# A change to a kernel

A Trainium2 kernel in raw Bass. Each change is traced through the code before it is run; then its result is given, and at the end why.

## The inputs

From the reference program:

~~~python
D_MODEL = 1024
BATCH = 1
SEQ = 1024
DEPTH = 2
GRID_W = 64
CTX_LEN = 256
N_MIXERS = 2
D_RNN = 1024
RG_HEADS = 8
RG_BLOCK = D_RNN // RG_HEADS
RG_CONV = 4
RG_C = 8.0
POOL_WINDOWS = (2, 4, 8, 16)
N_POOL_GROUPS = len(POOL_WINDOWS)
POOL_GROUP = D_MODEL // N_POOL_GROUPS
D_FF = 3 * D_MODEL
FFN_CONV = 3
N_MOD = 6
N_RG_LAYERS = (DEPTH + 1) // 2
N_POOL_LAYERS = DEPTH // 2
EPS = 1e-6
kernel_name = "hybrid_rglru_pool_dit_trunk"
_drawn_inputs = setup_inputs
def setup_inputs(seed: int = 0) -> dict:
    key = jax.random.key(seed)
    ks = iter(jax.random.split(key, 32))
    f32 = jnp.float32
    def nrm(shape, scale):
        return jax.random.normal(next(ks), shape, f32) * scale
    a0 = jax.random.uniform(next(ks), (N_RG_LAYERS, 2, D_RNN), f32, 0.9, 0.999)
    return {
        "x": nrm((BATCH, SEQ, D_MODEL), 1.0),
        "c": nrm((BATCH, D_MODEL), 1.0),
        "ctx": nrm((BATCH, CTX_LEN, D_MODEL), 1.0),
        "c_ctx": nrm((D_MODEL,), 1.0),
        "ada_w": nrm((DEPTH, D_MODEL, N_MOD * D_MODEL), 0.5 * D_MODEL ** -0.5),
        "ada_b": nrm((DEPTH, N_MOD * D_MODEL), 0.01),
        "norm_pre_mix": 1.0 + nrm((DEPTH, D_MODEL), 0.05),
        "norm_post_mix": 1.0 + nrm((DEPTH, D_MODEL), 0.05),
        "norm_pre_ffn": 1.0 + nrm((DEPTH, D_MODEL), 0.05),
        "norm_post_ffn": 1.0 + nrm((DEPTH, D_MODEL), 0.05),
        "rg_w_in": nrm((N_RG_LAYERS, D_MODEL, 2 * D_RNN), D_MODEL ** -0.5),
        "rg_conv_w": nrm((N_RG_LAYERS, RG_CONV, D_RNN), RG_CONV ** -0.5),
        "rg_conv_b": nrm((N_RG_LAYERS, D_RNN), 0.01),
        "rg_gate_a_w": nrm((N_RG_LAYERS, 2, RG_HEADS, RG_BLOCK, RG_BLOCK), RG_BLOCK ** -0.5),
        "rg_gate_a_b": nrm((N_RG_LAYERS, 2, D_RNN), 0.01),
        "rg_gate_x_w": nrm((N_RG_LAYERS, 2, RG_HEADS, RG_BLOCK, RG_BLOCK), RG_BLOCK ** -0.5),
        "rg_gate_x_b": nrm((N_RG_LAYERS, 2, D_RNN), 0.01),
        "rg_lambda": jnp.log(a0) - jnp.log1p(-a0),
        "rg_w_out": nrm((N_RG_LAYERS, D_RNN, D_MODEL), D_RNN ** -0.5),
        "pool_w": nrm((N_POOL_LAYERS, N_POOL_GROUPS, POOL_GROUP, POOL_GROUP), POOL_GROUP ** -0.5),
        "pool_b": nrm((N_POOL_LAYERS, D_MODEL), 0.01),
        "pool_scale": 1.0 + nrm((N_POOL_LAYERS, D_MODEL), 0.1),
        "ffn_w_up": nrm((DEPTH, D_MODEL, 2 * D_FF), D_MODEL ** -0.5),
        "ffn_conv_w": nrm((DEPTH, FFN_CONV, D_FF), FFN_CONV ** -0.5),
        "ffn_conv_b": nrm((DEPTH, D_FF), 0.01),
        "ffn_w_down": nrm((DEPTH, D_FF, D_MODEL), D_FF ** -0.5),
    }
def setup_inputs(seed=0):
    import zlib
    import numpy as np
    out = dict(_drawn_inputs(seed))
    spreads = {}
    factors = {'ctx': 4.244,
     'norm_post_mix': 2.679,
     'norm_post_ffn': 2.917,
     'rg_conv_b': 6.093,
     'rg_gate_a_b': 39.289,
     'rg_gate_x_b': 23.543,
     'pool_b': 8.0,
     'ffn_conv_b': 8.0}
    for name, (base, spread) in spreads.items():
        noise = np.random.default_rng([zlib.crc32(name.encode()), seed]).standard_normal(out[name].shape)
        drawn = base * np.exp(spread * noise) if base else spread * noise
        out[name] = __import__('jax').numpy.asarray(drawn.astype(out[name].dtype))
    for name, factor in factors.items():
        out[name] = (out[name] * factor).astype(out[name].dtype)
    return out
~~~

## The kernel

This version passes the check below. Parts that the changes do not touch are left out, as marked.

~~~python
from contextlib import ExitStack
import concourse.bass as bass
from concourse import mybir
P = 128
D = 1024
T = 1024
NC_ = 256
KT = D // P
HF = 512
NH = 8
FJ = 3 * D // P
GW = 64
GR = T // GW
WINDOWS = (2, 4, 8, 16)
# ... lines 15 to 26 left out
BAND_AT = [0]
# ... lines 28 to 38 left out
def build_trunk(nc, xT, ctxT, params, ada, wA, wB, wC, gatew, poolw, poolcnt, ident_in, outT):
    with ExitStack() as top:
        def sb(name, shape, dt=F32, scope=top):
            return scope.enter_context(nc.sbuf_tensor(name, shape, dt))
        def sem(name):
            return top.enter_context(nc.semaphore(name))
# ... lines 45 to 57 left out
        raw = {"A": rawA, "B": sb("rawB", [P, D]), "C": rawC}
        W_hi = {s: sb(f"W{s}_hi", [P, D], F32R) for s in "ABC"}
        W_lo = {"A": sb("WA_lo", [P, D], F32R), "B": sb("WB_lo", [P, D], F32R), "C": WC_lo}
        S = [sb("S0", [P, T]), S1]
# ... lines 62 to 70 left out
        ident = sb("ident", [P, P])
# ... lines 72 to 75 left out
        rms_c = sb("rms_c", [P, 2])
        rstd_c = sb("rstd_c", [P, 2])
# ... lines 78 to 81 left out
        ada_first, ctx_x, ctx_sq, diag_c = overlay(
            ("ada_first", [P, ADA0, D]), ("ctx_x", [P, KT, NC_]), ("ctx_sq", [P, KT, NC_]), ("diag_c", [P, 2, P]))
        rec, u, RA0, Hc_hi, Hc_lo, RA1, IB0, IB1, TH0, TH1, gw = overlay(
# ... lines 85 to 111 left out
        OPS = {"11": (W_hi["A"], W_lo["A"], 0), "12": (W_hi["A"], W_lo["A"], HF),
# ... lines 113 to 128 left out
        def ready_at(name, t, first=False):
# ... lines 130 to 142 left out
        OUT = {"11": 2, "12": 3, "S4": 6, "S1": 7, "S2": 2, "S3": 3, "22": 2}
        ZT_hi, ZT_lo = overlay(("ZT_hi", [P, KT, T], F32R), ("ZT_lo", [P, KT, T], F32R))
        band, cnt1, edge = overlay(96, ("band", [P, BAND_AT[-1]], F32R), ("cnt1", [P, T]),
                                   ("edge", [P, len(WINDOWS), 2, GW]))
        pool_w, spare = overlay(128 + 1 / 128, ("pool_w", [P, 2, D]), ("spare", [P, 2 * D], F32R))
        cc, cnt_row = overlay(145 + 1 / 128, ("cc", [P, 3, len(WINDOWS) * KT]), ("cnt_row", [P, P]))
        cnt3, = overlay(120 + 1 / 128, ("cnt3", [P, T]))
        cnt = (raw["C"][:], cnt1[:], Ub[:, 0:T], cnt3[:])
        ps = top.enter_context(nc.psum_tensor("ps", [P, 8, 512], F32))
        AB01, AB23, AB45, AB67 = (ps[:, b:b + 2, :] for b in (0, 2, 4, 6))
        par_full, ctx_full, const_full = sem("par_full"), sem("ctx_full"), sem("const_full")
# ... lines 154 to 179 left out
        csq_made, cssq_done, crms_made = sem("ctx_sq_made"), sem("ctx_ssq_done"), sem("ctx_rms_made")
        crstd_made, cdiag_made, crb_done = sem("ctx_rstd_made"), sem("ctx_diag_made"), sem("ctx_rb_done")
        cscaled, caffine, chi, hc_ready = sem("ctx_scaled"), sem("ctx_affine"), sem("ctx_hi"), sem("ctx_h_ready")
# ... lines 183 to 196 left out
        tile_affine, band_step, band_ready = sem("tile_affine"), sem("band_step"), sem("band_ready")
        cols_full, cols_made = sem("cnt_cols_full"), sem("cnt_cols_made")
        cols_step, cols_ready = sem("cnt_cols_step"), sem("cnt_cols_ready")
        z_done, zt_hi, zt_lo = sem("z_done"), sem("zt_hi"), sem("zt_lo")
        cdiag_step, pool_evac, pool_biased = sem("cnt_diag_made"), sem("pool_evac"), sem("pool_biased")
# ... lines 202 to 204 left out
        block = top.enter_context(nc.Block())
# ... lines 206 to 214 left out
        LO_POOL = [(0, 0), (0, 1), (1, 0), (1, 1), (1, 2)]
        LO_DVE = [(0, k) for k in range(2, KT)] + [(1, k) for k in range(3, KT)]
        def gated_at(h, k):
            return H_BASE[1] + GATED.index((h, k)) + 1
# ... lines 219 to 224 stand in the diff
        def form(q, h):
            if (q, h) == (4, 0):
                return "acc"
            if q == 0:
# ... lines 229 to 232 left out
        def adds_to(q, h, chain, pairs, tree=0):
            each = {"chain": chain, "tree": pairs + tree, "late": pairs, "acc": 0, "pool": KT - 1}
            return sum(each[form(n, h)] for n in range(q))
# ... lines 236 to 241 left out
        def evens_to(q, h):
            each = {"tree": 3, "late": 2, "acc": 0, "pool": 0}
            return sum(chain_end(n, h) - 1 if form(n, h) == "chain" else each[form(n, h)] for n in range(q))
# ... lines 245 to 248 left out
        def trees_to(q, h):
            return sum(form(n, h) == "tree" for n in range(q))
# ... lines 251 to 258 left out
        def square_cols(q, h, p):
            src, at = square_slot(q, h, p)
            return src[:, at:at + HF]
# ... lines 262 to 272 left out
        def _(sp_):
# ... lines 274 to 302 left out
            sp_.dma_start(ctx_x[:], ctxT).then_inc(ctx_full, 16)
            load_first(0)
            load_first(1)
            sp_.dma_start(ident[:], ident_in).then_inc(const_full, 16)
# ... lines 307 to 354 left out
            sp_.dma_start(cnt_row[0:4 * KT], poolcnt.rearrange("g (i p) -> (g i) p", p=P)).then_inc(cols_full, 16)
# ... lines 356 to 423 left out
            for g in (1, 2, 3, 0):
                if g == 3:
                    sp_.wait_ge(d_done, 8 * FJ)
                sp_.dma_start(cnt[g], poolcnt[g:g + 1, :].to_broadcast([P, T])).then_inc(cnt_full[g], 16)
# ... lines 428 to 437 left out
        def _(pe):
            def product(s, w_cols, pieces, first=True, last=True):
                for w, part in ((W_hi[s], 0), (W_hi[s], 1), (W_lo[s], 0)):
                    for out, hi, lo in pieces:
                        mm = pe.matmul(out, w[:, w_cols:w_cols + P], (hi, lo)[part],
                                       start=first and w is W_hi[s] and part == 0,
                                       stop=last and w is W_lo[s])
                return mm
            def piece(banks, hi, lo, k, h):
                return banks[:, h], hi[:, k, hs(h)], lo[:, k, hs(h)]
            def ada_direct(out):
                pe.wait_ge(e_full, 32)
                pe.wait_ge(e1_full, 32)
                for i, tile in enumerate((E, E_first)):
                    for k in range(KT):
                        mm = pe.matmul(out[:, i:i + 1], tile[:, k], silu_c[:, k, 0:1], start=k == 0, stop=k == KT - 1)
                mm.then_inc(ada_out, 1)
            def unit(s, n, banks):
                pe.wait_ge(w_ready[s], n + 1)
                for k in range(KT):
                    mm = product(s, k * P, [piece(banks, H_hi, H_lo, k, h) for h in range(2)], k == 0, k == KT - 1)
                mm.then_inc(unit_done[s], 1)
            def first_units(h, context):
                units = (("A", ps[:, 1:3, :]), ("B", AB67))
                order = [(u, k) for k in range(KT) for u in units]
                if h:
                    order = [(u, k) for u in units for k in range(KT)]
                for (s, banks), k in order:
# ... lines 466 to 471 stand in the diff
                            pe.wait_ge(hc_ready, 1)
                            for j in range(KT):
                                mm = product(s, j * P, [(context, Hc_hi[:, j], Hc_lo[:, j])], j == 0, j == KT - 1)
                        mm.then_inc(unit_done[s], 1)
            def ada_columns(n_red, n, out):
                pe.wait_ge(red_made, n_red)
                for i in range(n):
                    mm = pe.matmul(out[:, i:i + 1], red[:, i], ones[:, 0:1], start=True, stop=True)
                mm.then_inc(ada_out, 1)
            def column_sums(q, h, src, at, first, last):
                for t in range(4):
                    mm = pe.matmul(ps[:, ssq_bank(q, h), 4 * h + t:4 * h + t + 1], src[:, at + t * P:at + t * P + P],
                                   ones[:, 0:1], start=first and t == 0, stop=last and t == 3)
                if last:
                    mm.then_inc(ssq_done[h], 1)
# ... lines 487 to 516 left out
            def add_squares(q, h, ps_):
                for p in ps_:
                    pe.wait_ge(sq_made[h], 8 * q + p + 1)
                    pe.matmul(ps[:, 5], ident[:], square_cols(q, h, p), start=p == 0, stop=p == KT - 1)\
                        .then_inc(acc_done, 1)
            def spread(q, h):
                pe.wait_ge(rstd_made[h], q + 1)
                for t in range(4):
                    mm = pe.matmul(ps[:, rb_bank(q, h), t * P:t * P + P],
                                   rstd[:, 4 * h + t:4 * h + t + 1].to_broadcast([P, P]), ident[:],
                                   start=True, stop=True)
                mm.then_inc(rb_done[h], 1)
            def norm(q, h):
                square_sums(q, h)
                spread(q, h)
# ... lines 532 to 535 left out
            def part_columns(steps, first, n, at):
                pe.wait_ge(part_step, steps)
                for i in range(n):
                    for v in range(2):
                        c = 2 * (first + i) + v
                        mm = pe.matmul(ps[:, 2, c:c + 1], ada_part[:, v, at + i], ones[:, 0:1], start=True, stop=True)
                return mm
# ... lines 543 to 547 left out
            for t in range(2):
                mm = pe.matmul(ps[:, 0, t:t + 1], diag_c[:, t], ones[:, 0:1], start=True, stop=True)
            mm.then_inc(cssq_done, 1)
            for n in range(1, 4):
                ada_tile(n)
            pe.wait_ge(cdiag_made, 1)
            pe.matmul(ps[:, 3, 0:NC_], ones[:], diag_c[:], start=True, stop=True).then_inc(crb_done, 1)
            part_columns(16, 4, 4, 0)
            square_sums(0, 0)
            pe.wait_ge(ada_first_full[2], 16)
            ada_tile(8)
            ada_tile(9)
            part_columns(32, 10, 2, 4)
# ... lines 561 to 567 stand in the diff
                    ada_columns(4 * hd, 4, ps[:, 3, 0:4])
                    pe.wait_ge(g_made, hd)
                    unit("B", hd, AB67)
                pe.wait_ge(gw_full, 16 * hd + 16)
                pe.wait_ge(u_made, hd + 1)
                for gi in range(4):
# ... lines 574 to 580 left out
                    for out, src in ((ps[:, b, 0:NC_], u[:, 0:NC_]), (ps[:, b + 1], u[:, LAT:LAT + HF]),
                                     (ps[:, b + 2], u[:, LAT + HF:TA])):
                        mm = pe.matmul(out, gw[:, gi], src, start=True, stop=True)
                    mm.then_inc(gate_done, 1)
                if not last:
# ... lines 586 to 588 left out
                    for k in range(KT):
                        pieces = [piece(ps[:, 1:3, :], H_hi, H_lo, k, h) for h in range(2)]
                        pieces.append((ps[:, 0, 0:NC_], Hc_hi[:, k], Hc_lo[:, k]))
                        mm = product(s, k * P, pieces, k == 0, k == KT - 1)
                    mm.then_inc(unit_done[s], 1)
# ... lines 594 to 605 left out
            for m in range(KT):
# ... lines 607 to 614 left out
                for k in range(KT - 1):
                    if m == 0:
                        wait_gated(0, k)
                    mm = product(s, k * P, [piece(ps[:, m:m + 1], H_hi, H_lo, k, 0)], k == 0, False)
                mm.then_inc(unit_done[s], 1)
# ... lines 620 to 624 left out
            for m in range(KT):
# ... lines 626 to 628 left out
                for k in range(KT):
# ... lines 630 to 642 left out
                    mm = product(s, k * P, [(ps[:, m % 4], H_hi[:, k, hs(1)], H_lo[:, k, hs(1)])],
                                 k == 0, k == KT - 1)
                mm.then_inc(unit_done[s], 1)
# ... lines 646 to 705 left out
            def quarter(name, t, first=False):
                hi, lo, at = OPS[name]
                right = AGAINST[name]
                pe.wait_ge(op_ready, ready_at(name, t, first))
                for k in range(KT // 2):
# ... lines 711 to 714 left out
                    for w, part in ((hi, 0), (hi, 1), (lo, 0)):
                        mm = pe.matmul(ps[:, OUT[name]], w[:, at + k * P:at + k * P + P], right[part][:, k],
                                       start=k == 0 and w is hi and part == 0,
                                       stop=k == KT // 2 - 1 and w is lo)
                mm.then_inc(op_done, 1)
# ... lines 720 to 747 left out
            def first_pair(L, h):
# ... lines 749 to 753 left out
                for (s, banks), k in order:
# ... lines 755 to 761 left out
                    if (L, h, s) == (0, 0, "A"):
# ... lines 763 to 766 left out
                        if k == 7:
                            spread(1, 1)
                    if (L, h, s, k) == (1, 0, "A", 4):
                        square_sums(5, 1)
                    if (L, h, s, k) == (1, 0, "A", 7):
                        spread(5, 1)
                    mm = product(s, k * P, [piece(banks, H_hi, H_lo, k, h)], k == 0, k == KT - 1)
                    if h == 1 and k == KT - 1:
                        mm.then_inc(extra_done if s == "C" else unit_done[s], 1)
            def ffn(L):
                first_pair(L, 0)
                if L == 0:
                    pe.wait_ge(cols_full, 16)
                    pe.matmul(ps[:, 6, 8:8 + 4 * KT], cnt_row[0:4 * KT], ident[0:4 * KT, 0:4 * KT],
# ... lines 781 to 787 left out
                for k in range(KT):
                    mm = product("A", k * P, [piece(AB67, H_hi, H_lo, k, h) for h in range(2)], k == 0, k == KT - 1)
                mm.then_inc(unit_done["A"], 1)
# ... lines 791 to 802 left out
            def z_tile(i, hook=False):
# ... lines 804 to 806 left out
                if i >= 3:
                    pe.wait_ge(zt_lo, i - 2)
                for g in range(4):
                    if hook and g == 2:
                        spread(4, 1)
                    if i % 4 == 0:
                        pe.wait_ge(tile_affine, 2 * i + 2 * g + 2)
                    for k in range(2):
                        c = (g % 2) * 512 + k * 256
                        mm = pe.matmul(ps[:, b + g // 2, (g % 2) * 256:(g % 2) * 256 + 256],
                                       Y[:, 2 * g + k, i * P:i * P + P], pool_w[:, g // 2, c:c + 256],
                                       start=k == 0, stop=k == 1)
                mm.then_inc(z_done, 1)
            def window_sums(n):
                h, mt = n // KT, BOX_TILES[n]
# ... lines 822 to 850 stand in the diff
                z_tile(i)
            square_sums(4, 1)
            z_tile(3, hook=True)
            for i in range(4, KT):
                z_tile(i)
            for n in range(2 * KT):
# ... lines 857 to 859 left out
                if n == 10:
                    spread(5, 0)
            square_sums(6, 0)
            spread(6, 0)
            ffn(1)
        @block.scalar
        def _(act):
            A = act.activation
            def round_hi(s, n):
# ... lines 869 to 871 left out
                A(W_hi[s][:], raw[s][:], ACT.Copy).then_inc(w_hi[s], 1)
            def round_down(L, j):
# ... lines 874 to 877 left out
                A(W_hi["C"][:], raw["C"][:], ACT.Copy).then_inc(w_hi["C"], 1)
            def round_op(name, L, j):
                t = step_at(L, j)
                dst, _, at = OPS[name]
                if name in ("S1", "S2", "S4"):
                    act.wait_ge(made, made_at(name, t))
                    src, src_at = So_raw, at
                else:
                    s = "A" if name[0] == "1" else "B"
                    src, src_at = raw[s], at
# ... lines 888 to 894 left out
                A(dst[:, at:at + HF], src[:, src_at:src_at + HF], ACT.Copy).then_inc(op_hi, 1)
# ... lines 896 to 916 left out
            def fill_h(i, L, ffn_part, h, ks=range(KT)):
                for k in ks:
# ... lines 919 to 922 left out
                    else:
                        A(Y[:, k, hs(h)], Y[:, k, hs(h)], ACT.Identity, bias=M[:, c:c + 1]).then_inc(affine_made, 1)
                        act.wait_ge(affine_made, AFFINE_BASE[i] + 4 * h + k // 2 + 1)
                        A(H_hi[:, k, hs(h)], Y[:, k, hs(h)], ACT.Copy).then_inc(h_hi, 1)
# ... lines 927 to 934 left out
            A(ctx_sq[:], ctx_x[:], ACT.Square).then_inc(csq_made, 1)
            act.wait_ge(memset_done, 3)
            act.wait_ge(cssq_done, 1)
            A(rms_c[:], ps[:, 0, 0:2], ACT.Sqrt, scale=1.0 / D, bias=eps[:, 0:1]).then_inc(crms_made, 1)
# ... lines 939 to 944 left out
                act.wait_ge(x1_full[m // 2], 16)
                square(0, 1, m, Y[:, m, hs(1)])
            round_hi("B", 0)
            act.wait_ge(coef_ready, 1)
# ... lines 949 to 954 stand in the diff
                A(H_hi[:, k, hs(h)], Y[:, k, hs(h)], ACT.Copy).then_inc(h_hi, 1)
            def head(hd, last=False):
                first = isinstance(hd, int) and hd == 0
                act.wait_ge(unit_done["A"], hd + 1)
                if not first:
                    act.wait_ge(u_made, hd)
                A(rec[:, 2:2 + NC_], ps[:, 0, 0:NC_], ACT.Copy)
                A(rec[:, 2 + LAT:2 + TA], flat(ps[:, 1:3, :]), ACT.Copy).then_inc(rec_evac, 1)
# ... lines 963 to 1001 left out
                if first:
                    act.wait_ge(extra_full, 32)
                    A(W_hi["C"][:], rawC[:], ACT.Copy).then_inc(extra_hi, 1)
# ... lines 1005 to 1021 left out
            def round_extra(L):
# ... lines 1023 to 1027 left out
                A(W_hi["C"][:], raw["C"][:], ACT.Copy).then_inc(extra_hi, 1)
            def round_second(L):
                act.wait_ge(raw_full["A"], 16 * raw_at("A", L, 1) + 16)
                act.wait_ge(unit_done["A"], unit_at("A", L) + 1)
                A(W_hi["A"][:], raw["A"][:], ACT.Copy).then_inc(w_hi["A"], 1)
            for m in range(KT):
                act.wait_ge(out0_done, m + 1)
                square(1, 0, m, ps[:, m])
                A(Y[:, m, hs(0)], ps[:, m], ACT.Copy).then_inc(y_evac, 1)
# ... lines 1037 to 1045 left out
            for m in range(KT):
# ... lines 1047 to 1055 left out
                if m < 5:
                    A(Y[:, m, hs(1)], ps[:, m % 4], ACT.Copy).then_inc(y_evac, 1)
                if m == KT - 1:
                    fill_ffn(0, 0, (6, 7))
                    round_hi(s, n + 1)
                    for e in (5, 6):
                        A(Y[:, e, hs(1)], ps[:, e % 4], ACT.Copy).then_inc(y_evac, 1)
# ... lines 1063 to 1075 left out
            def round_t(L, n):
                for k in range(KT // 2):
                    act.wait_ge(t_raw, 16 * L + (0, 8, 4, 12)[n] + k + 1)
                    A(T_hi[n][:, k], T_raw[n][k], ACT.Copy).then_inc(t_hi, 1)
# ... lines 1080 to 1085 left out
            def copy_p1(t):
# ... lines 1087 to 1091 left out
                A(t1[:], ps[:, OUT["11"]], ACT.Copy).then_inc(t1_made, 1)
            def copy_u(L, j, banks):
# ... lines 1094 to 1099 left out
                A(Ub[:, 1:T + 1], flat(banks), ACT.Copy).then_inc(u_evac, 1)
# ... lines 1101 to 1104 left out
            def round_f(L, j):
                act.wait_ge(f_mul, DN * L + j + 1)
                A(F_hi[:], S[1][:], ACT.Copy).then_inc(f_hi, 1)
# ... lines 1108 to 1138 left out
            def copy_down(L, m):
                act.wait_ge(d_done, 8 * FJ * L + m + 1)
                A(Y[:, m], flat((AB01, AB45, AB23)[m % 3]), ACT.Copy).then_inc(d_copied, 1)
# ... lines 1142 to 1220 left out
            for n in range(2 * KT):
                h, mt = n // KT, BOX_TILES[n]
# ... lines 1223 to 1240 left out
        def _(pool):
# ... lines 1242 to 1315 left out
            for k in range(KT):
                pool.tensor_scalar(ctx_x[:, k], ctx_x[:, k], cAc[:, k:k + 1], Mc[:, k:k + 1], ALU.mult, ALU.add)\
                    .then_inc(caffine, 1)
                if k % 2:
                    lo_of_odd(0, 0, (k,))
            pool.wait_ge(chi, 1)
            TT(Hc_lo[:], ctx_x[:], Hc_hi[:].bitcast(F32), ALU.subtract).then_inc(hc_ready, 1)
# ... lines 1323 to 1333 left out
            def head(hd, last=False):
# ... lines 1335 to 1341 left out
                for d in range(1 if last else 2):
                    pool.wait_ge(gate_evac, 4 * hd + 2 * d + 2)
                    TT(IB[d][:], IB[d][:], u[:], ALU.mult).then_inc(iu_made, 1)
# ... lines 1345 to 1349 left out
            TT(W_lo["C"][:], rawC[:], W_hi["C"][:].bitcast(F32), ALU.subtract).then_inc(extra_ready, 1)
# ... lines 1351 to 1377 left out
            def lo_of_op(name, L, j):
                t = step_at(L, j)
                hi, lo, at = OPS[name]
# ... lines 1381 to 1387 left out
                TT(lo[:, at:at + HF], src, hi[:, at:at + HF].bitcast(F32), ALU.subtract).then_inc(op_ready, 1)
            def ffn_first(L):
# ... lines 1390 to 1398 left out
                for k in range(KT // 2):
                    pool.wait_ge(t_hi, 16 * L + 12 + k + 1)
                    TT(T_lo[3][:, k], T_raw[3][k], T_hi[3][:, k].bitcast(F32), ALU.subtract)\
# ... lines 1402 to 1404 left out
            def f_remainder(L, j, dst=F_lo):
                pool.wait_ge(f_hi, DN * L + j + 1)
                TT(dst[:], S[1][:], F_hi[:].bitcast(F32), ALU.subtract).then_inc(f_ready, 1)
            def ffn_step(L, j):
# ... lines 1409 to 1414 left out
                if last:
                    pool.wait_ge(lastw_hi, L + 1)
                    TT(W_lo["A"][:], raw["B"][:], W_hi["A"][:].bitcast(F32), ALU.subtract)\
# ... lines 1418 to 1442 left out
            pool.memset(edge[:], 1.0).then_inc(band_step, 1)
            for g, w in enumerate(WINDOWS):
                pool.wait_ge(band_step, 2 * g + 1)
                pool.affine_select(edge[:, g], edge[:, g], [[-GW, 2], [-1, GW]], ALU.is_ge, 0.0, base=w // 2,
                                   channel_multiplier=1).then_inc(band_step, 1)
                pool.wait_ge(band_step, 2 * g + 2)
                pool.affine_select(edge[:, g], edge[:, g], [[GW, 2], [1, GW]], ALU.is_ge, 0.0, base=w // 2 - 1,
                                   channel_multiplier=-1).then_inc(band_step, 1)
            pool.wait_ge(band_step, 9)
            pool.memset(edge[GW:P, :, 0], 0.0)
            pool.memset(edge[0:GW, :, 1], 0.0).then_inc(band_step, 1)
            pool.wait_ge(band_step, 10)
            pool.wait_ge(ssq_done[0], 5)
            for g, w in enumerate(WINDOWS):
                rows = band[:, BAND_AT[g]:BAND_AT[g + 1]].rearrange("p (r c) -> p r c", c=GW)
# ... lines 1458 to 1472 stand in the diff
            for s in "AB":
                lo_of_unit(s, unit_at(s, 1))
            for n in (6, 7):
                count_diagonal(n)
# ... lines 1477 to 1487 left out
        def _(dve):
# ... lines 1489 to 1517 left out
            def norm_scale(q, h):
                c = slice(4 * h, 4 * h + 4)
                dve.wait_ge(rms_made[h], q + 1)
                if q:
                    dve.wait_ge(rb_done[h], q)
                dve.reciprocal(rstd[:, c], rms[:, c]).then_inc(rstd_made[h], 1)
# ... lines 1524 to 1530 left out
            def ada_quad(hd):
# ... lines 1532 to 1534 left out
                for k in range(KT):
                    rows, s_k = quad[:, :, k * P:k * P + P], silu_c[:, k, 0:1]
                    if k == 0:
                        TS(total, rows, s_k, None, ALU.mult).then_inc(quad_step, 1)
                        continue
                    dve.wait_ge(quad_step, 7 * hd + k)
                    if k < KT - 1:
                        STT(total, rows, s_k, total, ALU.mult, ALU.add).then_inc(quad_step, 1)
                    else:
                        dve.wait_ge(ada_out, hd + 1)
                        STT(red[:], rows, s_k, total, ALU.mult, ALU.add).then_inc(red_made, 4)
# ... lines 1546 to 1548 left out
            def coefs(i, L, ffn_part):
                a, o = 48 * L + 24 * ffn_part, 8 * L
                STT(cA[:, i], M[:, a + 8:a + 16], 1.0,
                    col(("npre_mix", "npre_ffn")[ffn_part], o, 8), ALU.add, ALU.mult)
            def shift_steps(L):
                a = 48 * L + 24
                TT(dM[:], M[:, a + 4:a + 8], M[:, a:a + 4], ALU.subtract)
            def gates(i, L, ffn_part):
                a, o = 48 * L + 24 * ffn_part, 8 * L
                return TT(cG[:, i], M[:, a + 16:a + 24], col(("npost_mix", "npost_ffn")[ffn_part], o, 8), ALU.mult)
            def scale_tiles(i, q, h, src, fill=True, ks=range(KT)):
                dve.wait_ge(rb_done[h], q + 1)
                for k in ks:
                    STT(Y[:, k, hs(h)], src[:, k, hs(h)], cA[:, i, k:k + 1], ps[:, rb_bank(q, h)],
                        ALU.mult, ALU.mult).then_inc(x_scaled, 1)
                    if fill and k % 2:
# ... lines 1565 to 1567 left out
                        STT(H_lo[:, e, hs(h)], Y[:, e, hs(h)], M[:, c:c + 1], H_hi[:, e, hs(h)].bitcast(F32),
                            ALU.add, ALU.subtract).then_inc(h_ready[0], 1)
            def gate_tiles(i, q, h, ms):
                dve.wait_ge(rb_done[h], q + 1)
                for m in ms:
                    STT(Y[:, m, hs(h)], Y[:, m, hs(h)], cG[:, i, m:m + 1], ps[:, rb_bank(q, h)],
                        ALU.mult, ALU.mult).then_inc(y_scaled, 1)
# ... lines 1575 to 1592 left out
            dve.reciprocal(sp[:, 6], sp[:, 4]).then_inc(softplus_step, 1)
            TT(sp[:, 3], sp[:, 3], sp[:, 1], ALU.mult).then_inc(softplus_step, 1)
            dve.wait_ge(softplus_step, 10)
            TT(sp[:, 3], sp[:, 3], sp[:, 6], ALU.mult).then_inc(softplus_step, 1)
            TS(sp[:, 7], col("lam", 0, 16), -1.0, 0.0, ALU.mult, ALU.max).then_inc(softplus_step, 1)
            dve.wait_ge(softplus_step, 12)
            TT(sp[:, 3], sp[:, 3], sp[:, 7], ALU.add).then_inc(softplus_step, 1)
            dve.wait_ge(softplus_step, 13)
            dve.wait_ge(memset_done, 3)
            TS(s_tanh[:], sp[:, 3], 0.5 * RG_C, None, ALU.mult)
            TS(s_exp[:], sp[:, 3], -RG_C, None, ALU.mult).then_inc(lam_ready, 1)
            TT(pbs[:], col("pool_b", 0, 8), col("pool_scale", 0, 8), ALU.mult)
# ... lines 1605 to 1620 stand in the diff
                        if step > 1:
                            dve.wait_ge(part_step, step - 1)
                        if k == 0:
                            TS(total, rows, s_k, None, ALU.mult).then_inc(part_step, 1)
                        else:
                            STT(total if k < KT - 1 else ada_part[:, v, at:at + n], rows, s_k, total,
# ... lines 1627 to 1638 stand in the diff
            TT(Mc[:], first[:, :, 1], col("ada_b", 0, ADA0), ALU.add).then_inc(ada_added, 1)
            dve.wait_ge(ada_added, 1)
            coefs(0, 0, 0)
            STT(cAc[:], Mc[:, 8:16], 1.0, col("npre_mix", 0, 8), ALU.add, ALU.mult).then_inc(coef_ready, 1)
            dve.wait_ge(coef_ready, 1)
# ... lines 1644 to 1651 stand in the diff
                if not (isinstance(hd, int) and hd == 0):
                    dve.wait_ge(gate_done, 4 * hd)
                    dve.wait_ge(iu_made, 2 * hd)
                TS(u[:], rec[:, 0:TA], col("rg_conv_w", hd), col("rg_conv_b", hd), ALU.mult, ALU.add)\
                    .then_inc(conv_step, 1)
                for tap in range(1, 4):
                    dve.wait_ge(conv_step, 3 * hd + tap)
                    STT(u[:], rec[:, tap:tap + TA], col("rg_conv_w", tap * NH + hd), u[:], ALU.mult, ALU.add)\
                        .then_inc(conv_step if tap < 3 else u_made, 1)
            def scans(hd, d, iu=iu_made):
                n = 2 * hd + d + 1
                dve.wait_ge(sqrt_made, n)
                STT(TH[d][:], RA[d][:], 1.0, TH[d][:], ALU.add, ALU.mult).then_inc(mult_made, 1)
                dve.wait_ge(mult_made, n)
                dve.wait_ge(iu, n if iu is iu_made else 1)
                TT(IB[d][:], IB[d][:], TH[d][:], ALU.mult).then_inc(b_made, 1)
# ... lines 1668 to 1670 left out
                dve.tensor_tensor_scan(h[0], a[0], b[0], 0.0, ALU.mult, ALU.add).then_inc(scan_ctx, 1)
                dve.wait_ge(scan_ctx, n)
                dve.tensor_tensor_scan(h[1], a[1], b[1], h[0][:, NC_ - 1:NC_], ALU.mult, ALU.add)\
                    .then_inc(scan_done, 1)
            def combine(hd):
# ... lines 1676 to 1679 left out
                TT(Y[:, hd], Y[:, hd], TH[0][:, LAT:TA], ALU.mult).then_inc(gy_made, 1)
            def gated_lo(h, k):
                dve.wait_ge(h_hi, gated_at(h, k))
                TT(H_lo[:, k, hs(h)], Y[:, k, hs(h)], H_hi[:, k, hs(h)].bitcast(F32), ALU.subtract)\
                    .then_inc(gated_dve, 1)
            def head(hd, last=False):
                if last:
# ... lines 1687 to 1689 left out
                    TT(IB[1][:], IB[1][:], u[:], ALU.mult).then_inc(iu_last, 1)
# ... lines 1691 to 1716 left out
            norm_scale(1, 0)
# ... lines 1718 to 1722 left out
            norm_scale(2, 0)
# ... lines 1724 to 1729 left out
            norm_scale(1, 1)
# ... lines 1731 to 1734 left out
            norm_scale(2, 1)
# ... lines 1736 to 1741 left out
            def later_coefs():
# ... lines 1743 to 1747 left out
                gates(2, 1, 0)
                gates(3, 1, 1).then_inc(coef_ready, 1)
                dve.wait_ge(coef_ready, 4)
                dve.wait_ge(cols_step, 1)
# ... lines 1752 to 1757 stand in the diff
                    h, m = divmod(n, KT)
                    dve.wait_ge(d_done, 8 * (FJ * (L + 1) - 2) + n + 1)
                    TT(Y[:, m, hs(h)], Y[:, m, hs(h)], ps[:, (6, 7, 0, 1, 4, 5)[n % 6]], ALU.add)\
                        .then_inc(d_added, 1)
# ... lines 1762 to 1773 left out
                    if n == 11:
                        norm_scale(q, 0)
                gate_tiles(i, q, 0, range(4))
                norm_scale(q, 1)
                gate_tiles(i, q, 0, range(4, KT))
                if L == 0:
                    gate_tiles(i, q, 1, range(6))
                    norm_scale(4, 0)
            def right_raws(L):
# ... lines 1783 to 1785 left out
                def minus(out, x, y):
                    return TT(out, x, y, ALU.subtract)
# ... lines 1788 to 1790 left out
                for k in range(half):
# ... lines 1792 to 1795 left out
                    else:
                        STT(T_raw[2][k], Y[:, k + half, hs(1)], dM[:, k:k + 1], Y[:, k, hs(1)],
                            ALU.add, ALU.subtract).then_inc(t_raw, 1)
# ... lines 1799 to 1807 left out
                for k in range(half):
# ... lines 1809 to 1811 left out
                    else:
                        c = a + k + half
                        STT(T_raw[3][k], T_raw[1][k], M[:, c:c + 1], Y[:, k + half, hs(0)],
                            ALU.subtract, ALU.subtract).then_inc(t_raw, 1)
                dve.wait_ge(t_raw, 16 * L + 4 * half)
            def right_lo(L, n, ks=range(KT // 2)):
                for k in ks:
                    dve.wait_ge(t_hi, 16 * L + (0, 8, 4, 12)[n] + k + 1)
                    TT(T_lo[n][:, k], T_raw[n][k], T_hi[n][:, k].bitcast(F32), ALU.subtract)\
                        .then_inc(t_lo, 1)
            def conv_left(L, j):
                c = FJ * L + j
                dve.wait_ge(tap_done, c + 1)
                STT(S[0][:], Ub[:, 0:T], col("ffn_conv_w", 72 * L + j), S[0][:], ALU.mult, ALU.add)\
# ... lines 1826 to 1834 left out
            def gated(L, j):
                dve.wait_ge(gelu_done, FJ * L + j + 1)
                if isinstance(j, int) and j < 2:
# ... lines 1838 to 1842 left out
                    TT(S[1][:], S[0][:], flat(AB67 if j else AB45), ALU.mult).then_inc(f_mul, 1)
                else:
                    dve.wait_ge(d_done, 8 * (FJ * L + j))
                    dve.wait_ge(up_added, added_at("v0", step_at(L, j)))
                    TT(S[1][:], S[0][:], V[:], ALU.mult).then_inc(f_mul, 1)
            def ffn_first(L):
                if L == 0:
                    dve.wait_ge(cols_made, 1)
                    dve.wait_ge(ada_out, NH + 2)
                    dve.reciprocal(cc[:, 1], ps[:, 6, 8:8 + 4 * KT]).then_inc(cols_step, 1)
# ... lines 1853 to 1865 left out
            def ffn_step(L, j):
# ... lines 1867 to 1898 left out
                TT(V[:, hs(0)], U2[:], p["22"], ALU.subtract).then_inc(up_added, 1)
# ... lines 1900 to 1906 left out
                for h in range(2):
                    TT(S[1][:, hs(h)], S[0][:, hs(h)], V[:, hs(h)], ALU.mult).then_inc(last_mul, 1)
                for h in range(2):
                    dve.wait_ge(last_hi, 2 * L + h + 1)
                    TT(W_lo["B"][:, hs(h)], S[1][:, hs(h)], W_hi["B"][:, hs(h)].bitcast(F32),
                       ALU.subtract).then_inc(last_ready, 1)
# ... lines 1913 to 1920 left out
            def z_lo(i):
                dve.wait_ge(zt_hi, i + 1)
                TT(ZT_lo[:, i], flat((AB01, AB23, AB45)[i % 3]), ZT_hi[:, i].bitcast(F32), ALU.subtract)\
                    .then_inc(zt_lo, 1)
# ... lines 1925 to 1933 left out
            for n in range(2 * KT):
                h, mt = n // KT, BOX_TILES[n]
                if n < KT and n % 2 == 0:
                    dve.wait_ge(cnt_full[mt // 2], 16)
                dve.wait_ge(pool_mm, n + 1)
                TT(Y[:, mt, hs(h)], ps[:, n % 4], cnt[mt // 2][:, hs(h)], ALU.mult).then_inc(pool_evac, 1)
# ... lines 1940 to 2012 left out
~~~

## The check

Each version is built for the chip and then run in the instruction-level simulator with its race detector on. The run must end, and the outputs must be finite and agree with the reference within bounds. A version can fail by a data race, a semaphore race, a deadlock, NaN or inf, wrong values, a read of memory that it has not written, or a refusal by the build. The simulator fills memory that was never written with NaN and refuses most reads of bytes that still belong to an earlier tile.

## Change 1, to the kernel above

~~~diff
--- before.py
+++ after.py
@@ -219,6 +219,13 @@
         FILL = {0: 0, 1: 2, 3: 4}
         AFFINE_BASE = {0: 0, 1: 8, 3: 16}
         BOX_TILES = (6, 7, 4, 5, 2, 3, 0, 1) + tuple(range(KT))
+        BASE = 4
+        EDGES = ((0,), (0, 7), (0, 1, 6, 7), (0, 1, 2, 3, 5, 6, 7))
+        def edges(n):
+            h, g = n // 4, BOX_TILES[2 * n] // 2
+            return [i for i in EDGES[g] if i // 4 == h]
+        def cdiags_to(n):
+            return sum(bool(edges(i)) for i in range(n))
         def cnt_diag(n):
             b = n % 6
             return (W_hi["C"][:], spare[:, 0:D], spare[:, D:2 * D])[b // 2][:, b % 2 * HF:b % 2 * HF + HF]
@@ -466,6 +473,8 @@
                     if k == 0:
                         pe.wait_ge(w_ready[s], 1)
                     wait_h(pe, 0, h, k)
+                    if (h, s, k) == (0, "A", 4):
+                        spread(0, 1)
                     mm = product(s, k * P, [piece(banks, H_hi, H_lo, k, h)], k == 0, k == KT - 1)
                     if h and k == KT - 1:
                         if s == "A":
@@ -561,7 +570,6 @@
             spread(0, 0)
             part_columns(48, 12, 4, 6).then_inc(ada_out, 1)
             square_sums(0, 1)
-            spread(0, 1)
             def head(hd, last=False):
                 if not (isinstance(hd, int) and hd == 0):
                     pe.wait_ge(gate_evac, 4 * hd)
@@ -822,29 +830,36 @@
                 g, out = mt // 2, ps[:, n % 4]
                 w = WINDOWS[g]
                 if n == 0:
-                    pe.wait_ge(zt_lo, KT)
-                    pe.wait_ge(band_ready, 2 * len(WINDOWS))
+                    pe.wait_ge(band_ready, 3 * len(WINDOWS))
                 if n >= 4:
                     pe.wait_ge(pool_evac, n - 3)
-                if n % 2 == 0:
-                    pe.wait_ge(cdiag_step, n // 2 + 1)
-                own = range(4 * h, 4 * h + 4)
+                own = edges(n // 2)
                 def less_count(z, i, **flags):
                     c = (i - 4 * h) * P
                     return pe.matmul(out[:, c:c + P], z[:, i, mt * P:mt * P + P], cnt_diag(n // 2)[:, c:c + P],
                                      **flags)
+                def rows(i):
+                    top = 2 * i - w // 2 + 1
+                    return max(top, 8 * h), min(top + w + 1, 8 * h + 8)
+                tiles = [i for i in range(KT) if rows(i)[0] < rows(i)[1]]
+                tiles.sort(key=lambda i: rows(i) != (8 * h, 8 * h + 8))
+                covered = 8 * h
+                for i in tiles:
+                    r0, r1 = rows(i)
+                    if n == 0:
+                        pe.wait_ge(zt_lo, i + 1)
+                    for z in (ZT_hi, ZT_lo):
+                        split = z is ZT_hi and r0 < covered < r1
+                        for a0, a1 in ((r0, covered), (covered, r1)) if split else ((r0, r1),):
+                            at = BAND_AT[g] + (a0 - (2 * i - w // 2 + 1)) * GW
+                            mm = pe.matmul(out[:, (a0 - 8 * h) * GW:(a1 - 8 * h) * GW], z[:, i, mt * P:mt * P + P],
+                                           band[:, at:at + (a1 - a0) * GW], start=i == tiles[0] and z is ZT_hi,
+                                           stop=not own and z is ZT_lo and i == tiles[-1])
+                        covered = max(covered, r1)
+                if own and n % 2 == 0:
+                    pe.wait_ge(cdiag_step, cdiags_to(n // 2 + 1))
                 for i in own:
-                    less_count(ZT_hi, i, start=i == 4 * h, stop=False)
-                for i in range(KT):
-                    first = 2 * i - w // 2 + 1
-                    r0, r1 = max(first, 8 * h), min(first + w + 1, 8 * h + 8)
-                    if r0 >= r1:
-                        continue
-                    at = BAND_AT[g] + (r0 - first) * GW
-                    for z in (ZT_hi, ZT_lo):
-                        pe.matmul(out[:, (r0 - 8 * h) * GW:(r1 - 8 * h) * GW], z[:, i, mt * P:mt * P + P],
-                                  band[:, at:at + (r1 - r0) * GW], start=False, stop=False)
-                for i in own:
+                    less_count(ZT_hi, i, start=False, stop=False)
                     mm = less_count(ZT_lo, i, start=False, stop=i == own[-1])
                 mm.then_inc(pool_mm, 1)
             for i in range(3):
@@ -949,6 +964,8 @@
             fill_h(0, 0, 0, 0, (0, 1))
             norm_root(0, 1)
             fill_h(0, 0, 0, 0, range(2, KT))
+            act.wait_ge(caffine, KT)
+            A(Hc_hi[:], ctx_x[:], ACT.Copy).then_inc(chi, 1)
             fill_h(0, 0, 0, 1)
             def gated_hi(h, k):
                 act.wait_ge(gy_made, k + 1)
@@ -1458,15 +1475,25 @@
                 TT(rows[:, 0:w + 1:w], edge[:, g], edge[:, g], ALU.mult).then_inc(band_ready, 1)
                 TT(rows[:, 1:w], edge[:, g, 0:1].to_broadcast([P, w - 1, GW]),
                    edge[:, g, 1:2].to_broadcast([P, w - 1, GW]), ALU.add).then_inc(band_ready, 1)
-            pool.wait_ge(cols_ready, 1)
+            pool.wait_ge(cols_ready, 2)
+            for g, w in enumerate(WINDOWS):
+                own = band[:, BAND_AT[g] + (w // 2 - 1) * GW:BAND_AT[g] + (w // 2 + 1) * GW]
+                pool.wait_ge(band_ready, 2 * len(WINDOWS) + g)
+                TT(cnt_row[:], ident[:], cc[:, 0, 8 * g + BASE:8 * g + BASE + 1].to_broadcast([P, P]), ALU.mult)\
+                    .then_inc(band_step, 1)
+                pool.wait_ge(band_step, 11 + g)
+                TT(own, own.bitcast(F32), cnt_row[:], ALU.add).then_inc(band_ready, 1)
             def count_diagonal(n):
                 h, g = n // 4, BOX_TILES[2 * n] // 2
-                if n == 4:
-                    pool.wait_ge(band_ready, 2 * len(WINDOWS))
+                if not edges(n):
+                    return
                 if n >= 6:
                     pool.wait_ge(pool_mm, 2 * (n - 6) + 2)
-                TT(cnt_diag(n).rearrange("p (i c) -> p i c", c=P), ident[:].unsqueeze(1).to_broadcast([P, 4, P]),
-                   cc[:, 0, 8 * g + 4 * h:8 * g + 4 * h + 4].unsqueeze(2).to_broadcast([P, 4, P]), ALU.mult)\
+                i0, m = edges(n)[0], len(edges(n))
+                at = (i0 - 4 * h) * P
+                TT(cnt_diag(n)[:, at:at + m * P].rearrange("p (i c) -> p i c", c=P),
+                   ident[:].unsqueeze(1).to_broadcast([P, m, P]),
+                   cc[:, 2, 8 * g + i0:8 * g + i0 + m].unsqueeze(2).to_broadcast([P, m, P]), ALU.mult)\
                     .then_inc(cdiag_step, 1)
             for n in range(6):
                 count_diagonal(n)
@@ -1605,16 +1632,19 @@
             dve.wait_ge(csq_made, 1)
             dve.tensor_reduce(diag_c[:].rearrange("p t c -> p (t c)"), ctx_sq[:].rearrange("p k t -> p t k"),
                               mybir.AxisListType.X, ALU.add).then_inc(csq_made, 1)
-            dve.wait_ge(const_full, 16)
-            dve.wait_ge(crms_made, 1)
-            dve.reciprocal(rstd_c[:], rms_c[:]).then_inc(crstd_made, 1)
-            dve.wait_ge(crstd_made, 1)
-            TT(diag_c[:], ident[:].unsqueeze(1).to_broadcast([P, 2, P]),
-               rstd_c[:].unsqueeze(2).to_broadcast([P, 2, P]), ALU.mult).then_inc(cdiag_made, 1)
+            def context_diagonal():
+                dve.wait_ge(const_full, 16)
+                dve.wait_ge(crms_made, 1)
+                dve.reciprocal(rstd_c[:], rms_c[:]).then_inc(crstd_made, 1)
+                dve.wait_ge(crstd_made, 1)
+                TT(diag_c[:], ident[:].unsqueeze(1).to_broadcast([P, 2, P]),
+                   rstd_c[:].unsqueeze(2).to_broadcast([P, 2, P]), ALU.mult).then_inc(cdiag_made, 1)
             dve.wait_ge(silu_done, 1)
             def ada_parts(first, n, at, step):
                 dve.wait_ge(ada_first_full[first // 4], 16)
                 for k in range(KT):
+                    if step == 4:
+                        context_diagonal()
                     for v in range(2):
                         rows, s_k = ada_first[:, first:first + n, k * P:k * P + P], silu_c[:, k, v:v + 1]
                         total = ps[:, (1, 7)[v], 0:n * P].rearrange("p (u m) -> p u m", u=n)
@@ -1627,12 +1657,12 @@
                                 ALU.mult, ALU.add).then_inc(part_step, 1)
                         step += 1
             ada_parts(4, 4, 0, 0)
+            ada_parts(10, 2, 4, 16)
+            norm_scale(0, 0)
+            ada_parts(12, 4, 6, 32)
             dve.wait_ge(crb_done, 1)
             TT(ctx_x[:], ctx_x[:], ps[:, 3, 0:NC_].unsqueeze(1).to_broadcast([P, KT, NC_]), ALU.mult)\
                 .then_inc(cscaled, 1)
-            ada_parts(10, 2, 4, 16)
-            norm_scale(0, 0)
-            ada_parts(12, 4, 6, 32)
             dve.wait_ge(ada_out, 1)
             first = ps[:, 2, 0:2 * ADA0].rearrange("p (m v) -> p m v", v=2)
             TT(M[:, 0:ADA0], first[:, :, 0], col("ada_b", 0, ADA0), ALU.add)
@@ -1644,8 +1674,6 @@
             scale_tiles(0, 0, 0, Y, ks=range(4))
             norm_scale(0, 1)
             scale_tiles(0, 0, 0, Y, ks=range(4, KT))
-            dve.wait_ge(caffine, KT)
-            dve.tensor_copy(Hc_hi[:], ctx_x[:]).then_inc(chi, 1)
             scale_tiles(0, 0, 1, Y)
             def convolve(hd):
                 dve.wait_ge(rec_evac, hd + 1)
@@ -1752,6 +1780,10 @@
                 TS(cc[:, 2], cc[:, 1], ROUNDER, None, ALU.add).then_inc(cols_step, 1)
                 dve.wait_ge(cols_step, 2)
                 TS(cc[:, 0], cc[:, 2], -ROUNDER, -1.0, ALU.add, ALU.mult).then_inc(cols_ready, 1)
+                dve.wait_ge(cols_ready, 1)
+                counts = cc[:, 0].rearrange("p (g i) -> p g i", i=KT)
+                TT(cc[:, 2].rearrange("p (g i) -> p g i", i=KT), counts,
+                   counts[:, :, BASE:BASE + 1].to_broadcast([P, len(WINDOWS), KT]), ALU.subtract).then_inc(cols_ready, 1)
             def add_down_last(L):
                 i, q = 1 + 2 * L, 3 + 4 * L
                 for n in range(2 * KT):
~~~

### Trace

1. The hunks in order.
 - Helpers `BASE`, `EDGES`, `edges`, `cdiags_to`.
 - `spread(0, 1)` moves from after `square_sums(0, 1)` into `first_units`, at `(h, s, k) == (0, "A", 4)`.
 - `window_sums`: `zt_lo` waited per tile, `band_ready` 12, tile order, `start` flags, split outputs, a count correction only on `own`; banks `ps[:, n % 4]`.
 - ScalarE now writes `Hc_hi` (`caffine`, `chi`).
 - Pool adds the base diagonal to `band` through `cnt_row`, and `count_diagonal` reads `cc[:, 2]`.
 - VectorE: `context_diagonal` goes inside `ada_parts`, the `ctx_x` multiply reads bank 3 later, the `Hc_hi` copy goes, and `cc[:, 2]` is rewritten with a second `cols_ready`.

2. Helpers. `edges(n)` for n = 0..7 gives (0,1,2,3), (0,1), (0), (0), (), (7), (6,7), (5,6,7). A window of w covers rows r-w/2 .. r+w/2-1 of 16. For w=2 only row 0 is clipped. For w=4 rows 0, 1 and 15 are. For w=8 they are rows 0-3 and 13-15. For w=16 tile 4 holds counts from rows 16 and 15 high, and every other tile differs from it. `EDGES` matches, and the lists are contiguous. `cdiags_to(1..8)` = 1,2,3,4,4,5,6,7, which equals the increments that `count_diagonal` makes. An unseen wait on `cdiag_step` cannot be judged.

3. `spread(0, 1)`. Does the move make a cycle? The PE first passes `wait_h(pe, 0, 0, 4)`, so VectorE has reached `scale_tiles(..., ks=range(4, KT))`, which stands after `norm_scale(0, 1)`. That needs `rms_made[1]` from `norm_root(0, 1)`, which ScalarE issues after tiles 0 and 1 and which depends on the earlier `square_sums(0, 1)`. No cycle. In the h=0 pass the accumulating banks are 1 and 6; `rb_bank` is left out.

4. `context_diagonal`. `step` rises once per v, so `step == 4` holds only at k=2 of the first call; the bases 16 and 32 never give it. It waits for `crms_made`, which depends on `cssq_done`, issued by the PE before anything that waits for `part_step` 16. `cdiag_made` comes before `part_step` 16, while the PE waits for it before `part_columns(16, ...)`. This closes.

5. Bank 3. `ctx_x` times `ps[:, 3, 0:NC_]` now stands after `norm_scale(0, 0)`, so `spread(0, 0)` is no longer ordered behind that read. Whether they share a bank depends on `rb_bank`, whose body is left out. It stays undecided and carries no weight.

6. `Hc_hi` on ScalarE. The region overlays part of `diag_c`. ScalarE has `act.wait_ge(coef_ready, 1)`; VectorE raises that after `ada_out` 1, which the PE raises after the `crb_done` matmul, after `ada_tile(9)` and after `part_step` 48, so all readers of `diag_c` are done. `caffine` KT orders the reads of `ctx_x`. Pool's interleaved `lo_of_odd(0, 0, (k,))` needs only `fill_h(0, 0, 0, 0, ...)`, issued before the new wait. No cycle and no race here.

7. Band base. Output rows 2i and 2i+1 are blocks w/2-1 and w/2 of the w+1 blocks, so `own` is the right 128 columns. `band_step` stands at 10; product g makes 11+g, and the add waits for it. The next product waits for `band_ready` 8+g, which covers the previous add's read of `cnt_row`. The PE's earlier read of `cnt_row` is behind `cols_made`, then `cols_ready`. The final `band_ready` is 12, as the PE waits. Values are small integers.

8. `cc[:, 2]`. The overwrite follows `dve.wait_ge(cols_ready, 1)`, so the TS that reads the old contents has finished. Pool waits for 2. `cc[:, 2, 8 * g + i0]` is indexed by global tile, matching the PE's `c = (i - 4 * h) * P`. Slots 0 and 1 are reused at n=6 and 7 behind `pool_mm` 2 and 4. Sound.

9. `window_sums` arithmetic. n=0: mt=6, g=3, w=16, h=0. `rows(i)` is (0,8) for i=0..3, then (1,8), (3,8), (5,8), (7,8). i=0 starts the bank. A middle trip, w=2, h=0: (0,3), then (2,5) with `covered` 3, split into (2,3) and (3,5); (4,7); (6,8). w=2, h=1: (8,9), then (8,11) split at 9. The PSUM rule in the Trainium skill (`first_mm` clears the whole bank's bits, and later writes overwrite where the bit is clear) gives correct sums. For n=8 and 9 `own` is empty, and the stop falls on the last `ZT_lo` product; `mm` is set. n=15 has own (5,6,7) and stops at 7.

10. `window_sums`, the removed wait. The old code had `pe.wait_ge(zt_lo, KT)` before any write by n=0. The new code waits for `zt_lo` i+1 just before tile i. `zt_lo` i+1 covers the operand bytes `ZT_hi[:, i]` and `ZT_lo[:, i]`. Does it also cover the output bank? The output is `ps[:, 0]`. The z tiles leave PSUM by `flat((AB01, AB23, AB45)[i % 3])`: z tile 6 has 6 % 3 = 0, that is AB01, banks 0 and 1. Its VectorE read is the one that raises `zt_lo` to 7.

11. What the PE has observed on reaching n=0: `z_tile(i)` waits for `zt_lo` i-2, so z_tile(6) waited for 4 and z_tile(7) for 5. So `zt_lo >= 5` is all that is known. The first matmul of n=0 then waits for `zt_lo` 1, already met, and writes all 512 columns of bank 0 with `start=True`. The next writes need 2, 3, 4 and 5, also met. The reads of bank 0 for z tile 6 are bounded only by `zt_lo` 7, which the PE asks for at i=6.

12. Could `band_ready` 12 supply the order? Its last increments come from Pool, after `cols_ready`, `band_step` and `ssq_done[0]` 5. In the printed chain none follows `zt_lo` or `zt_hi`; `cols_ready` is raised in `later_coefs` work. It may delay the PE in time but orders nothing against `z_lo(6)`. PE program order orders z_tile(6)'s write before the window's write, not the readers between them. Lines 857 to 859 stand in the loop `for n in range(2 * KT):` after the z tiles and are not printed; they served a version in which the wait on `KT` did this job.

13. Banks 1 to 3 for n=1..3 are written after n=0 has waited for `zt_lo` 8, so only bank 0 at n=0 is exposed. The access pair is a TensorE write against VectorE's (and the high-part copy's) read of the same columns of bank 0. The Trainium skill's PSUM page says two engines on one bank and quadrant at once collide, and here the z data would be overwritten as well.

14. Weighing. The count algebra, band semaphores, context path and `Hc_hi` move hold as printed; the bank 3 question is open. The unordered overwrite of bank 0 by n=0 before z tile 6 is evacuated follows from printed lines and does not depend on timing for the race detector. The forecast is a data race in PSUM.

Verdict before the run: it fails with a data race (chance of passing: 8 in 100).

### Result

The version failed with a data race.

~~~text
PsumBankConflict: PSUM bank conflict (core 0): Activation READ(ps) and the earlier PE WRITE(ps) both use PSUM bank 0, partitions 0-31, and nothing orders them: the earlier instruction is PE instruction #4985 and engine Activation is only synchronized with PE instructions through #4974.
Prior Instruction I-2618 :  PE Matmult wait:S[zt_lo]>=2 out=[dt.float32@ps_set:[[4096, 128], [1, 512]]] in=[dt.float32r@band_set+1408:[[2176, 128], [1, 512]], dt.float32r@ZT_hi_set+1792:[[8192, 128], [1, 128]]] start_tensor_calc=False stop_tensor_calc=False tile_size=(128, 128) tile_position=(0, 0) 
Current Instruction I-4803 : ACT Activation wait:S[z_done]>=7 out=[dt.float32r@ZT_hi_set+6144:[[8192, 128], [1, 1024]]] in=[dt.float32@ps_set:[[4096, 128], [1, 1024]], 0, 1, 0] func=ActivationFunctionType.Copy  update:S[zt_hi]++1
~~~

## Trying a fix

Steps 10 and 11 found it: the message's PE write waits for `zt_lo` 2 and fills bank 0, while the Activation read, waiting for `z_done` 7 and raising `zt_hi`, still evacuates z tile 6. `zt_lo` 7 before the first write suffices.

~~~diff
--- before.py
+++ after.py
@@ -848,5 +848,5 @@
                     r0, r1 = rows(i)
                     if n == 0:
-                        pe.wait_ge(zt_lo, i + 1)
+                        pe.wait_ge(zt_lo, max(i + 1, KT - 1))
                     for z in (ZT_hi, ZT_lo):
                         split = z is ZT_hi and r0 < covered < r1
~~~

`z_lo(6)` waits for `zt_hi` 7, so `zt_lo` 7 covers both reads of AB01. Tile 7 still waits for 8, which protects banks 2 and 3 before n=2. All z tiles are issued before the wait, so no cycle arises. The run already passed the open bank 3 question without a message. What remains is a later fault in the window sums or the count corrections that the stop hid; their arithmetic recounts correctly. Chance of passing: 88 in 100.

The patched version passed the check.

The pass confirms that `zt_lo` 7 before the first write to bank 0 cures the fault; the patched version was not run on a chip. It adds no order beyond what the bank needs: the waits of 7 after the first are repeats. It gives up the overlap of the products of tiles 0 to 5 with the evacuation of z tile 6, and keeps the one with tile 7. A single wait for `zt_lo` 7 in the first block `if n == 0:`, with the per-tile waits for `i + 1` kept, would also do.

## Why change 1 failed

The rule comes from the code, the message and the PSUM page of the Trainium skill: a PE write and a ScalarE or VectorE read of one bank and quadrant collide if they run at once, and a write that comes before the read destroys the data. So the first write of n=0 needs an order behind both readers of z tile 6 in bank 0, besides the order behind the writes of its own operands. Before the change `pe.wait_ge(zt_lo, KT)` supplied both. A chip would be exposed to that collision and to z data overwritten before evacuation; not run.

The trace in hindsight. Steps 10 and 11 decided it: the bank of z tile 6, and a PE known to have seen no more than `zt_lo` 5 from `z_tile(7)`. The message names ScalarE's copy as the reader; step 10 stressed VectorE's read, and step 13 included the high-part copy.

The patched version passes with the bank 3 order of step 5 and the unprinted lines of step 12 unchanged, so the check had no objection there. Step 3 rested on the unprinted `wait_h`, step 5 on `rb_bank`, step 6 on the overlay offsets. The trace named no firm second fault, and the run showed none.

To carry over. When one wait for all tiles is split into a wait per operand tile, list what the old wait also ordered, in particular the evacuation of the PSUM bank that the first new matmul overwrites, and compare the count needed for that with the first split count.
